# A change to a kernel

A Trainium2 kernel in raw Bass. Each change is traced through the code before it is run; then its result is given, and at the end why.

## The inputs

From the reference program:

~~~python
D_MODEL = 1024
BATCH = 1
SEQ = 512
DEPTH = 2
DEC_BATCH = 8
DEC_SEQ = 1
PAST_LEN = 4096
PAGE_SIZE = 128
A_HEADS = 8
A_NOPE = 64
A_ROPE = 32
A_V = 64
A_Q_LORA = 384
A_KV_LORA = 256
ROPE_BASE = 10000.0
ATT_BLOCK = 128
SM_SCALE = (A_NOPE + A_ROPE) ** -0.5
B_HEADS = 4
B_DK = 128
B_DV = 128
B_CHUNK = 16
C_WIDTH = D_MODEL
C_KERNEL = 3
D_FF = ((8 * D_MODEL // 3 + 127) // 128) * 128
RMS_EPS = 1e-6
N_AB_LAYERS = (DEPTH + 1) // 2
N_C_LAYERS = DEPTH // 2
AB_SPLITS = (A_Q_LORA, A_KV_LORA, A_ROPE, B_HEADS * B_DK, B_HEADS * B_DK, B_HEADS * B_DV, B_HEADS * B_DV)
AB_IN = A_Q_LORA + A_KV_LORA + A_ROPE + 2 * B_HEADS * B_DK + 2 * B_HEADS * B_DV
AB_MIX = A_HEADS * A_V + B_HEADS * B_DV
kernel_name = 'hybrid_mla_hgrn2_shortconv_macaron_step'
_drawn_inputs = setup_inputs
def setup_inputs(seed: int = 0) -> dict:
    key = jax.random.key(seed)
    ks = jax.random.split(key, 24)
    f32 = jnp.float32
    n_pages = PAST_LEN // PAGE_SIZE
    n_pool = (DEC_BATCH * n_pages * 5) // 4
    def w(k, shape, fan_in):
        return jax.random.normal(k, shape, f32) * (fan_in ** -0.5)
    def gain(k, shape):
        return 1.0 + 0.05 * jax.random.normal(k, shape, f32)
    page_table = jax.random.permutation(ks[6], n_pool)[:DEC_BATCH * n_pages].reshape(DEC_BATCH, n_pages).astype(jnp.int32)
    return {
        'x_prompt': jax.random.normal(ks[0], (BATCH, SEQ, D_MODEL), f32),
        'x_sample': jax.random.normal(ks[1], (DEC_BATCH, DEC_SEQ, D_MODEL), f32),
        'cache_ckv': jax.random.normal(ks[2], (N_AB_LAYERS, n_pool, PAGE_SIZE, A_KV_LORA), f32),
        'cache_kpe': jax.random.normal(ks[3], (N_AB_LAYERS, n_pool, PAGE_SIZE, A_ROPE), f32),
        'state_hgrn': 0.5 * jax.random.normal(ks[4], (N_AB_LAYERS, DEC_BATCH, B_HEADS, B_DK, B_DV), f32),
        'state_conv': jax.random.normal(ks[5], (N_C_LAYERS, DEC_BATCH, C_KERNEL - 1, C_WIDTH), f32),
        'page_table': page_table,
        'norm_g': gain(ks[7], (DEPTH, 3, D_MODEL)),
        'final_norm_g': gain(ks[8], (D_MODEL,)),
        'w_ffn_gate': w(ks[9], (DEPTH, 2, D_MODEL, D_FF), D_MODEL),
        'w_ffn_up': w(ks[10], (DEPTH, 2, D_MODEL, D_FF), D_MODEL),
        'w_ffn_down': w(ks[11], (DEPTH, 2, D_FF, D_MODEL), D_FF),
        'w_in_ab': w(ks[12], (N_AB_LAYERS, D_MODEL, AB_IN), D_MODEL),
        'g_q_lora': gain(ks[13], (N_AB_LAYERS, A_Q_LORA)),
        'g_kv_lora': gain(ks[14], (N_AB_LAYERS, A_KV_LORA)),
        'w_uq': w(ks[15], (N_AB_LAYERS, A_Q_LORA, A_HEADS * (A_NOPE + A_ROPE)), A_Q_LORA),
        'w_ukv': w(ks[16], (N_AB_LAYERS, A_KV_LORA, A_HEADS * (A_NOPE + A_V)), A_KV_LORA),
        'hgrn_lower_bound': 0.1 * jax.random.normal(ks[17], (DEPTH + 1, B_HEADS * B_DK), f32),
        'g_hgrn_out': gain(ks[18], (N_AB_LAYERS, B_DV)),
        'w_out_ab': w(ks[19], (N_AB_LAYERS, AB_MIX, D_MODEL), AB_MIX),
        'w_in_c': w(ks[20], (N_C_LAYERS, D_MODEL, 3 * C_WIDTH), D_MODEL),
        'w_conv_c': w(ks[21], (N_C_LAYERS, C_KERNEL, C_WIDTH), C_KERNEL),
        'w_out_c': w(ks[22], (N_C_LAYERS, C_WIDTH, D_MODEL), C_WIDTH),
    }
def setup_inputs(seed=0):
    import zlib
    import numpy as np
    out = dict(_drawn_inputs(seed))
    spreads = {}
    factors = {'cache_ckv': 2.826, 'cache_kpe': 5.191, 'g_q_lora': 8.0}
    for name, (base, spread) in spreads.items():
        noise = np.random.default_rng([zlib.crc32(name.encode()), seed]).standard_normal(out[name].shape)
        drawn = base * np.exp(spread * noise) if base else spread * noise
        out[name] = jnp.asarray(drawn.astype(out[name].dtype))
    for name, factor in factors.items():
        out[name] = (out[name] * factor).astype(out[name].dtype)
    return out
~~~

## The kernel

This version passes the check below. Parts that the changes do not touch are left out, as marked.

~~~python
from contextlib import ExitStack
import numpy as np
import concourse.bass as bass
from concourse import mybir
from concourse.alu_op_type import AluOpType as ALU
F32 = mybir.dt.float32
F32R = mybir.dt.float32r
I32 = mybir.dt.int32
ACT = mybir.ActivationFunctionType
AX = mybir.AxisListType
P = 128
D_MODEL, SEQ, BATCH_D, D_FF = 1024, 512, 8, 2816
NP_TOK = SEQ
NT = SEQ + BATCH_D
HALF = NT // 2
KC = D_MODEL // P
FC = D_FF // P
HEADS, NOPE, ROPE, VDIM, Q_LORA, KV_LORA = 8, 64, 32, 64, 384, 256
QC, CC = Q_LORA // P, KV_LORA // P
BH, DK = 4, 128
CHUNK = 16
PAGE, PAGES, POOL = 128, 32, 320
# ... lines 23 to 25 left out
UNIT = 8 * P
# ... lines 27 to 31 left out
Z_Q, Z_G, Z_F, Z_I, Z_CQ, Z_CKV, Z_KPE = 0, 4, 8, 12, 16, 19, 21
# ... lines 33 to 44 left out
BLOCKS = SEQ // P
CH_BLK = P // CHUNK
GRP = 4
# ... lines 48 to 55 stand in the diff
WINDOW = 3 * (G_ROWS - HEADS) + 2 * HEADS
assert N_UNITS % 3 == 0
READS = {"ffn0": 0, "ab": 1, "ffn1": 2, "ffn2": 3, "c": 4, "ffn3": 5}
FFN_NO = {"ffn0": 0, "ffn1": 1, "ffn2": 2, "ffn3": 3}
C_IDENT, C_ONES, C_ROPE, C_CAUSAL, C_INTRA, C_CHUNK, C_EPS, C_SEL, C_W = 0, 128, 256, 776, 904, 1032, 1040, 1041, 1057
G_NORM, G_FINAL, G_Q, G_KV, G_LB, G_OUT, G_CONV, G_W = 0, 48, 56, 59, 61, 73, 74, 98
def build(nc, dram):
    ctx = ExitStack()
    with ctx:
        sems = {}
        def S(name):
            if name not in sems:
                sems[name] = ctx.enter_context(nc.semaphore(name))
            return sems[name]
        top = [(nc.sbuf_base + 31) // 32 * 32]
# ... lines 71 to 76 left out
        TOK = NT * 4
# ... lines 78 to 81 left out
        at_t = top[0]
        t1, t2, t3, acc = [tile(n, [P, NT]) for n in ("t1", "t2", "t3", "acc")]
        r = tile("r", [P, NT])
        cst = tile("cst", [P, C_W])
# ... lines 86 to 91 stand in the diff
        at_h = top[0]
        h_hi = tile("h_hi", [P, KC, NT], F32R)
        h_lo = tile("h_lo", [P, KC, NT], F32R)
        at_a = top[0]
        a_hi = tile("a_hi", [P, FC, NT], F32R)
        a_lo = tile("a_lo", [P, FC, NT], F32R)
        at_e = top[0]
        def tiles_at(start, *specs):
            out = []
            for name, shape, *dt in specs:
                out.append(tile(name, shape, dt[0] if dt else F32, offset=start))
                start += (int(np.prod(shape[1:])) * 4 + 31) // 32 * 32
            assert start <= nc.sbuf_usable_end, (name, start, nc.sbuf_usable_end)
            return out
# ... lines 106 to 109 left out
        v_blk = tiles_at(at_a + 26 * TOK, ("v_blk0", [P, CH_BLK, P]), ("v_blk1", [P, CH_BLK, P]))
        o_fac, = tiles_at(at_a + 26 * TOK, ("o_fac", [P, BH, NT]))
        q_t, k_t, v_t, prob, prob_t = tiles_at(at_a, ("q_t", [P, HEADS, NT]), ("k_t", [P, HEADS, SEQ]),
                                               ("v_t", [P, BLOCKS, HEADS * VDIM]), ("prob", [P, 10, P]), ("prob_t", [P, 10, P]))
        cq_hi, cq_lo, ckv_hi, ckv_lo, squares = tiles_at(
            at_h, ("cq_hi", [P, QC, NT], F32R), ("cq_lo", [P, QC, NT], F32R), ("ckv_hi", [P, CC, NT], F32R),
            ("ckv_lo", [P, CC, NT], F32R), ("squares", [P, 4, NT]))
        st0, st1, v_diag, s_tmp = tiles_at(at_h + 10 * TOK, ("st0", [P, BH, P]), ("st1", [P, BH, P]),
# ... lines 118 to 146 stand in the diff
        p_t = [p_t0, p_t1]
        s_fin, = tiles_at(at_t, ("s_fin", [P, BH, P]))
        w_uk, = tiles_at(at_t, ("w_uk", [NOPE, HEADS, KV_LORA]))
        v_ext, c_tail, c_last = tiles_at(at_a, ("v_ext", [P, 2 + NT]), ("c_tail", [P, KC, 2]), ("c_last", [P, KC, BATCH_D]))
        bank = [ctx.enter_context(nc.psum_tensor(f"bank{i}", [P, 512], F32)) for i in range(8)]
        ident = cst[:, C_IDENT:C_IDENT + P]
# ... lines 153 to 179 left out
        def multiply(slot, g, hi, lo, k0, chunks, first, last, wait_chunk=None):
            for hf in range(2):
                out = pair(g, hf)
                for c in range(chunks):
# ... lines 184 to 189 left out
                    mm = nc.tensor.matmul(out, wl, xh, start=False, stop=last and c == chunks - 1)
# ... lines 191 to 213 left out
        def chunk_act(res, d, dd, split=True):
            for hf in range(2):
# ... lines 216 to 222 left out
                to = acc if isinstance(d, int) and d == 0 else t2
# ... lines 224 to 226 left out
        def chunk_dve(res, d, dd, split=True):
# ... lines 228 to 254 left out
        def at(static, moving=0):
            return (static, static + moving)
        def over(eng, peel, total, per, body, tail=0):
# ... lines 258 to 269 left out
            return 3 if name == LAST else 0
        def o_block(h, b):
            return slice(b * P, (b + 1) * P)
# ... lines 273 to 292 stand in the diff
                with sp.Fori(0, (n_end - n_first) // 3) as i:
                    for k in range(3):
                        sp.wait_ge(S("w_lo_done"), 3 * i + (n_first + k - 2))
                        sp.dma_start(raw[k][:].rearrange("p c m -> p (c m)"), dram["w"][3 * i + (n_first + k)]) \
                            .then_inc(S(f"w_loaded{k}"), 16)
            sp.dma_start(x[:], dram["x"]).then_inc(S("x_loaded"), 16)
            sp.dma_start(gain[:], dram["gain"]).then_inc(S("gain_loaded"), 16)
            for n in range(3):
                sp.dma_start(raw[n][:].rearrange("p c m -> p (c m)"), dram["w"][n]).then_inc(S(f"w_loaded{n}"), 16)
            sp.dma_start(cst[:], dram["cst"]).then_inc(S("cst_loaded"), 16)
# ... lines 303 to 312 stand in the diff
                sp.dma_start(dram["y"][:, n], x[:, n, :]).then_inc(S("y_stored"), 16)
            sp.wait_ge(S("y_stored"), 16 * KC)
        @block.gpsimd
        def _(pool):
            for i in range(2):
                pool.memset(att[i][:], 0.0).then_inc(S("att_zeroed"), 1)
            pool.dma_start(conv_st[:], dram["conv_st"]).then_inc(S("conv_st_loaded"), 16)
            pool.wait_ge(S("conv_st_loaded"), 16)
            pool.dma_start(dram["conv_s"][:, :, 0, :], conv_st[:, :, 1, :]).then_inc(S("conv_old_stored"), 16)
            pool.wait_ge(S("drained"), 2 * (G0["ab"] + 1))
            pool.dma_start(t3[:, 0:SEQ], dram["scan"]).then_inc(S("scan_loaded"), 16)
# ... lines 324 to 327 left out
            for b in range(BATCH_D):
# ... lines 329 to 333 left out
                pool.dma_start(st[b % 2][:], dram["state"][b]).then_inc(S(f"st_loaded{b % 2}"), 16)
                if b >= 1:
                    pool.wait_ge(S("s_new"), b)
                    pool.dma_start(dram["state_s"][b - 1], st[(b - 1) % 2][:]).then_inc(S(f"st_stored{(b - 1) % 2}"), 16)
                if b == 0:
                    pool.wait_ge(S("final_kept"), BH)
                    pool.dma_start(dram["state_p"], s_fin[:]).then_inc(S("s_fin_stored"), 16)
            pool.wait_ge(S("s_new"), BATCH_D)
# ... lines 342 to 355 stand in the diff
            pool.dma_start(dram["conv_s"][:, :, 1, :], c_last[:]).then_inc(S("conv_s_stored"), 16)
            for name in ("ckv", "k_pe", "s_fin", "conv_old", "conv_p", "conv_s"):
                pool.wait_ge(S(f"{name}_stored"), 16)
            for i in range(2):
                pool.wait_ge(S(f"st_stored{i}"), 16 * BATCH_D // 2)
        @block.scalar
        def _(act):
# ... lines 363 to 468 left out
            def qkv():
# ... lines 470 to 475 left out
                for h in range(HEADS):
                    act.activation(k_t[NOPE:NOPE + ROPE, h, :], k_pe[NOPE:NOPE + ROPE, 0:SEQ], ACT.Copy).then_inc(S("k_kept"), 1)
                for h in range(HEADS):
                    act.wait_ge(S("k_done"), h + 1)
                    act.activation(k_t[0:NOPE, h, :], bank[h % 4][0:NOPE, :], ACT.Copy).then_inc(S("k_kept"), 1)
# ... lines 481 to 498 stand in the diff
                        act.wait_ge(S("max_scaled"), i + 1)
                        if b == 0 and i:
                            act.wait_ge(S("p_transposed"), 3 * i)
                        act.activation(prob[:, tri(b):tri(b + 1), :].rearrange("p a k -> p (a k)"), score_at[b], ACT.Exp,
                                       bias=mx_p[:, 1, b:b + 1], scale=SM_SCALE, accum_out=sum_p[:, 0, b:b + 1]) \
# ... lines 504 to 512 left out
                    if t == 15:
                        rows = slice(i % 2 * VDIM, (i % 2 + 1) * VDIM)
                        act.wait_ge(S("o_a_mm"), i + 1)
                        act.activation(m_hi[rows, i // 2, 0:SEQ], bank[4][rows, :], ACT.Copy).then_inc(S("oa_hi_done"), 1)
                def softmax(i, d):
# ... lines 518 to 528 left out
                    if d == 6:
# ... lines 530 to 532 left out
                        act.activation(p_t[i % 2][:, :, :, 0:HEADS], p_turned, ACT.Copy).then_inc(S("p_hi_kept"), 1)
                        act.activation(p_own[i % 2][0:1, 0:HEADS], bank[3][0:1, 256:256 + HEADS], ACT.Copy).then_inc(S("p_hi_kept"), 1)
                    if d == 10:
                        act.wait_ge(S("self_turned"), i + 1)
                        if i:
                            act.wait_ge(S("pv_done"), i)
                        act.activation(self_row[0:1, :], bank[3][0:1, 0:CC * P], ACT.Copy).then_inc(S("self_kept"), 1)
# ... lines 540 to 553 stand in the diff
                    act.activation(m_hi[rows, i // 2, SEQ:NT], bank[0][rows, i * BATCH_D:(i + 1) * BATCH_D], ACT.Copy) \
                        .then_inc(S("oa_hi_done"), 1)
            def conv():
# ... lines 557 to 596 left out
        def _(dve):
# ... lines 598 to 715 left out
            def hgrn():
# ... lines 717 to 728 left out
                for m in range(BH * BLOCKS):
                    h, b = divmod(m, BLOCKS)
                    dve.wait_ge(S("state_mm"), m + 1)
                    for c in range(CH_BLK):
                        e = CH_BLK * m + c
                        kv = bank[4 + c // 4][:, (c % 4) * P:(c % 4 + 1) * P]
                        to = s_ring[:, (e + 1) % (2 * CH_BLK), :]
# ... lines 736 to 788 left out
            def qkv():
# ... lines 790 to 811 left out
                for t in range(BLOCKS):
                    if t < BLOCKS - 1:
                        dve.wait_ge(S("v_mm"), t + 1)
                    else:
                        dve.wait_ge(S("half_done"), 2 * (U0["ukv"] + UKV_UNITS))
                    dve.tensor_copy(v_t[:, t, :], bank[4 + t][:]).then_inc(S("v_kept"), 1)
# ... lines 818 to 843 stand in the diff
                        dve.wait_ge(S("s_mm"), i + 1)
                        s = score_at[b]
                        dve.tensor_tensor(s[:, b * P:(b + 1) * P], s[:, b * P:(b + 1) * P], causal, ALU.add).then_inc(S("s_masked"), 1)
                        dve.wait_ge(S("s_masked"), BLOCKS * i + b + 1)
                        dve.reduce_max(mx_p[:, 0, b:b + 1], s, AX.X).then_inc(S("max_taken"), 1)
                    if t == 4:
                        dve.wait_ge(S("max_taken"), BLOCKS * (i + 1))
                        if i:
                            dve.wait_ge(S("p_exp"), BLOCKS * i)
                        dve.tensor_scalar(mx_p[:, 1, :], mx_p[:, 0, :], -SM_SCALE, None, ALU.mult).then_inc(S("max_scaled"), 1)
# ... lines 854 to 860 left out
                    if t == 15:
                        rows = slice(i % 2 * VDIM, (i % 2 + 1) * VDIM)
# ... lines 863 to 892 left out
                def result(i, e):
                    if e == JOBS_SEQ:
# ... lines 895 to 898 left out
                        dve.tensor_scalar(o_sb[0:2 * HEADS, :], bank[2][0:2 * HEADS, 0:CC * P], inv[i % 2][0:2 * HEADS, :], None, ALU.mult) \
                            .then_inc(S("o_sb_kept"), 1)
                    if e == JOBS_SEQ + 5:
                        dve.wait_ge(S("o_turned"), i + 1)
                        dve.tensor_copy(o_lat[:, :, :, i], bank[3][:, 0:CC * HEADS].rearrange("p (c h) -> p c h", c=CC)).then_inc(S("o_lat_ready"), 1)
# ... lines 904 to 919 stand in the diff
                    rows = slice(i % 2 * VDIM, (i % 2 + 1) * VDIM)
                    dve.wait_ge(S("oa_hi_done"), 2 * HEADS)
                    dve.tensor_tensor(m_lo[rows, i // 2, SEQ:NT], bank[0][rows, i * BATCH_D:(i + 1) * BATCH_D],
                                      m_hi[rows, i // 2, SEQ:NT], ALU.subtract).then_inc(S("oa_lo_done"), 1)
# ... lines 924 to 980 left out
            for k in range(3):
                dve.tensor_tensor(lb[:, k, :], logit[k], lb[:, 3, :], ALU.subtract).then_inc(S("lb_step"), 1)
            for d in range(KC):
# ... lines 984 to 989 stand in the diff
            dve.tensor_tensor(lb[:, 3, :], lb[:, 3, :], lb[:, 2, :], ALU.add).then_inc(S("lb_step"), 1)
            dve.wait_ge(S("lb_step"), 5)
# ... lines 992 to 1014 left out
        def _(pe):
            mm = nc.tensor.matmul
# ... lines 1017 to 1075 left out
            def ab_in():
                in_columns("ab", AB_UNITS, Z_PEEL, 3)
                g0 = G0["ab"]
                for k, chunks in enumerate((range(QC), range(QC, QC + CC))):
# ... lines 1080 to 1082 left out
                    for hf in range(2):
                        for c in chunks:
                            sq = squares[:, c, half[hf]] if c < 4 else acc[:, half[hf]]
                            last = mm(bank[6 + hf][:, 0:HALF], ones, sq, start=c == chunks[0], stop=c == chunks[-1])
                        last.then_inc(S("cq_summed"), 1)
            def hgrn():
# ... lines 1089 to 1101 left out
                for m in range(BH * BLOCKS):
# ... lines 1103 to 1106 left out
                    for k in range(2):
                        last = mm(bank[4 + k][:], kdv[m % 2][:, 0, :], v_blk[m % 2][:, 4 * k:4 * k + 4, :], start=True, stop=True)
# ... lines 1109 to 1118 left out
                    for c in range(1 if b == 0 else 0, CH_BLK):
# ... lines 1120 to 1122 left out
                        cols = slice(b * P + c * CHUNK, b * P + (c + 1) * CHUNK)
                        last = mm(out[:, c * CHUNK:(c + 1) * CHUNK], s_ring[:, e % (2 * CH_BLK), :], qe[:, h, cols],
# ... lines 1125 to 1128 left out
                for b in range(BATCH_D):
# ... lines 1130 to 1134 left out
                    for h in range(BH):
                        at_o = h * BATCH_D + b
                        last = mm(bank[6][:, at_o:at_o + 1], st[b % 2][:, h, :], z[:, Z_Q + h, SEQ + b:SEQ + b + 1], start=True, stop=True)
# ... lines 1138 to 1142 left out
            def qkv():
# ... lines 1144 to 1146 left out
                for h in range(HEADS):
# ... lines 1148 to 1150 left out
                    for hf in range(2):
                        out = pair(g0 + h, hf)
                        for c in range(QC):
# ... lines 1154 to 1158 left out
                            last = mm(out, wl, xh, start=False, stop=c == QC - 1)
# ... lines 1160 to 1168 left out
                for h in range(HEADS):
                    if h >= 4:
                        pe.wait_ge(S("k_kept"), HEADS + h - 3)
                    for c in range(CC):
# ... lines 1173 to 1175 left out
                        last = mm(out, w[c][1][:, h, :], xh, start=False, stop=c == CC - 1)
                    last.then_inc(S("k_done"), 1)
                for t in range(BLOCKS):
                    tok = slice(t * P, (t + 1) * P)
                    for c in range(CC):
# ... lines 1181 to 1184 left out
                        last = mm(out, xh, wl, start=False, stop=c == CC - 1)
                        if t == BLOCKS - 1:
                            one.then_inc(S("half_done"), 1)
                            last.then_inc(S("half_done"), 1)
                    if t < BLOCKS - 1:
                        last.then_inc(S("v_mm"), 1)
            def attention():
# ... lines 1192 to 1238 stand in the diff
                        if i:
                            pe.wait_ge(S("o_sb_kept"), i)
                    pe.wait_ge(S("c_lo_done"), n + 1)
                    for j in range(JOB):
                        g, page = divmod(JOB * e + j, GRP)
                        for moving in (hi, lo):
                            last = mm(out, p_t[i % 2][:, page, g, :], moving[:, j, 0:KV_LORA], start=e == 0 and j == 0 and moving is hi, stop=False)
                    last.then_inc(S("job_done"), 1)
# ... lines 1247 to 1249 left out
                def prompt(i, t):
                    if t == 0:
                        if i:
                            pe.wait_ge(S("pt_kept"), 3 * i)
                        for b in range(BLOCKS):
                            last = mm(score_at[b], q_t[0:NOPE + ROPE, i, b * P:(b + 1) * P], k_t[0:NOPE + ROPE, i, 0:(b + 1) * P],
                                      start=True, stop=True)
                        last.then_inc(S("s_mm"), 1)
                    if t == 10:
                        pe.wait_ge(S("p_ready"), BLOCKS * (i + 1))
                        for e in range(10):
                            last = nc.tensor.transpose(bank[5 + e // 4][:, (e % 4) * P:(e % 4 + 1) * P], prob[:, e, :], ident)
                            if e in (3, 7, 9):
                                last.then_inc(S("p_transposed"), 1)
                    if t == 14:
# ... lines 1265 to 1268 left out
                        for b in range(BLOCKS):
                            for k in range(b + 1):
                                last = mm(bank[4][:, b * P:(b + 1) * P], v_t[:, k, vals], prob_t[:, tri(b) + k, :], start=k == 0, stop=k == b)
                        last.then_inc(S("o_a_mm"), 1)
                def softmax(i, d):
                    if d == 2:
# ... lines 1275 to 1279 left out
                        mm(bank[3][0:1, 0:G_ROWS], mx[0:G_ROWS, :], ident[0:G_ROWS, 0:G_ROWS], start=True, stop=True).then_inc(S("mx_turned"), 1)
                    if d == 3:
                        pe.wait_ge(S("mx_copied"), i + 1)
                        mm(bank[3][0:G_ROWS, 64:65], mx_rep[0:1, :], ones[0:1, 0:1], start=True, stop=True).then_inc(S("mx_spread"), 1)
                    if d == 5:
                        pe.wait_ge(S("s_exp"), i + 1)
                        for j in range(GRP):
                            nc.tensor.transpose(bank[3][:, j * G_ROWS:(j + 1) * G_ROWS], p_all[0:G_ROWS, j * P:(j + 1) * P], ident[0:G_ROWS, 0:G_ROWS])
                        nc.tensor.transpose(bank[3][0:1, 256:320], p_all[0:G_ROWS, GRP * P:GRP * P + 1], ident[0:G_ROWS, 0:G_ROWS])
                        mm(bank[3][0:2 * HEADS, 320:321], sel[0:G_ROWS, :], row_sum[0:G_ROWS, :], start=True, stop=True).then_inc(S("p_turned"), 1)
# ... lines 1290 to 1296 stand in the diff
                        pe.wait_ge(S("o_sb_kept"), i + 1)
                        pe.wait_ge(S("self_kept"), min(i + 2, BATCH_D))
                        for c in range(CC):
                            last = mm(bank[3][:, c * HEADS:(c + 1) * HEADS], o_sb[0:2 * HEADS, c * P:(c + 1) * P], sel[0:2 * HEADS, 0:HEADS],
                                      start=True, stop=True)
                        last.then_inc(S("o_turned"), 1)
                for k in range(S_JOBS + LAG):
# ... lines 1304 to 1315 left out
                for i in range(HEADS):
                    pr_heads = slice(i // 2 * 2, i // 2 * 2 + 2)
                    for c in range(CC):
                        last = mm(bank[0][:, i * BATCH_D:(i + 1) * BATCH_D], w_uv[:, c, pr_heads, :].rearrange("p h v -> p (h v)"),
# ... lines 1320 to 1349 left out
def ffn_units(i, l, s):
    gate, up = (units(i[n][l, s]) for n in ("w_ffn_gate", "w_ffn_up"))
    both = np.stack([gate, up], axis=1).reshape(-1, P, UNIT)
# ... lines 1353 to 1358 left out
def lay_out(i):
    w_in = i["w_in_ab"][0]
    cuts = np.cumsum([Q_LORA, KV_LORA, ROPE, BH * DK, BH * DK, BH * DK])
    c_q, c_kv, k_pe, q_b, f_b, i_b, g_b = np.split(w_in, cuts, axis=1)
# ... lines 1363 to 1390 left out
    cst[96:128, C_ROPE:C_ROPE + NT] = np.concatenate([-sin, sin])
    t = np.arange(P)
    cst[:, C_CAUSAL:C_CAUSAL + P] = np.where(t[None, :] <= t[:, None], 0.0, NEG)
    cst[:, C_INTRA:C_INTRA + P] = (t[:, None] <= t[None, :]) & (t[:, None] // CHUNK == t[None, :] // CHUNK)
    cst[:, C_CHUNK:C_CHUNK + CH_BLK] = t[:, None] // CHUNK == np.arange(CH_BLK)[None, :]
    cst[:, C_EPS] = EPS
    cst[:, C_SEL:C_SEL + 2 * HEADS] = t[:, None] % HEADS == np.arange(2 * HEADS)[None, :] % HEADS
# ... lines 1398 to 1406 stand in the diff
        "pages": i["page_table"].reshape(1, -1).astype(np.int32),
        "state": i["state_hgrn"][0].transpose(0, 2, 1, 3),
        "conv_st": by_chunk(i["state_conv"][0]).transpose(0, 3, 2, 1),
        "w_uk": w_ukv[:, :, :NOPE].transpose(2, 1, 0), "w_uv": w_ukv[:, :, NOPE:].reshape(CC, P, HEADS, VDIM).transpose(1, 0, 2, 3),
    }
OUTS = {"y": (P, KC, NT), "ckv": (P, CC, NT), "k_pe": (ROPE, NT), "state_p": (P, BH, P), "state_s": (BATCH_D, P, BH, P),
        "conv_p": (P, KC, 2), "conv_s": (P, KC, 2, BATCH_D)}
def kernel(**inputs):
# ... lines 1415 to 1419 left out
    dram = {k[3:]: nc.dram_tensor(k, a.shape, mybir.dt.from_np(a.dtype), kind="ExternalInput").ap() for k, a in arrays.items()}
    for k, shape in OUTS.items():
        dram[k] = nc.dram_tensor(f"out_{k}", shape, F32, kind="ExternalOutput").ap()
    build(nc, dram)
    got = run_bass_kernel_spmd(nc, [arrays], core_ids=[0]).results[0]
    y, ckv, k_pe, state_p, state_s, conv_p, conv_s = (got[f"out_{k}"] for k in OUTS)
    y = y.transpose(2, 1, 0).reshape(NT, D_MODEL)
    ckv = ckv.transpose(2, 1, 0).reshape(NT, KV_LORA)
    k_pe = k_pe.T
# ... lines 1429 to 1433 left out
~~~

## The check

Each version is built for the chip and then run in the instruction-level simulator with its race detector on. The run must end, and the outputs must be finite and agree with the reference within bounds. A version can fail by a data race, a semaphore race, a deadlock, NaN or inf, wrong values, a read of memory that it has not written, or a refusal by the build. The simulator fills memory that was never written with NaN and refuses most reads of bytes that still belong to an earlier tile.

## Change 1, to the kernel above

~~~diff
--- before.py
+++ after.py
@@ -48,8 +48,10 @@
 N_GRP = PAGES // GRP
 G_ROWS = N_GRP * HEADS
 JOB = 2
-S_W = 2 * P + ROPE
-RING, SPLITS = 6, 3
+SK = 3
+SR = (KV_LORA + ROPE) // SK
+S_W = SK * P
+S_RING, V_RING, HI_RING = 6, 6, 5
 JOBS_SEQ = PAGES // JOB
 S_JOBS = BATCH_D * JOBS_SEQ
 LAG = JOBS_SEQ + 7
@@ -86,6 +88,7 @@
         gain = tile("gain", [P, G_W])
         pages = tile("pages", [1, BATCH_D * PAGES], I32)
         conv_st = tile("conv_st", [P, KC, 2, BATCH_D])
+        at_kpe = top[0]
         k_pe = tile("k_pe", [P, NT])
         rope_r = tile("rope_r", [P, NT])
         lb = tile("lb", [P, 4, BH])
@@ -118,29 +121,32 @@
                                            ("v_diag", [P, BH, P]), ("s_tmp", [P, BH, P]))
         st = [st0, st1]
         ckv, = tiles_at(at_h + 14 * TOK, ("ckv", [P, CC, NT]))
-        rings = tiles_at(at_h, *[(f"s_raw{i}", [P, JOB, S_W]) for i in range(RING)],
-                         *[(f"v_raw{i}", [P, JOB, KV_LORA]) for i in range(RING)],
-                         ("self_row", [P, CC * P]), ("o_sb", [P, CC * P]), ("mx_p", [P, 2, BLOCKS]), ("sum_p", [P, 2, BLOCKS]),
+        rings = tiles_at(at_h, *[(f"s_raw{i}", [P, JOB, S_W]) for i in range(S_RING)],
+                         *[(f"v_raw{i}", [P, JOB, KV_LORA]) for i in range(V_RING)],
+                         ("o_sb", [P, CC * P]), ("mx_p", [P, 2, BLOCKS]), ("sum_p", [P, 2, BLOCKS]),
                          ("mx", [P, 1]), ("mx_row", [P, HEADS]), ("mx_rep", [P, G_ROWS]), ("shift", [P, 1]),
                          ("row_sum", [P, 1]), ("inv0", [P, 1]), ("inv1", [P, 1]), ("own", [P, BATCH_D]),
                          ("p_own0", [P, 2 * HEADS]), ("p_own1", [P, 2 * HEADS]))
-        s_raw, v_raw = rings[:RING], rings[RING:2 * RING]
-        self_row, o_sb, mx_p, sum_p, mx, mx_row, mx_rep, shift, row_sum, inv0, inv1, own, p_own0, p_own1 = rings[2 * RING:]
-        assert (2 * RING * JOB * P * 2 + RING * JOB * ROPE) * 4 < 14 * TOK
+        s_raw, v_raw = rings[:S_RING], rings[S_RING:S_RING + V_RING]
+        o_sb, mx_p, sum_p, mx, mx_row, mx_rep, shift, row_sum, inv0, inv1, own, p_own0, p_own1 = rings[S_RING + V_RING:]
+        s_lo_at = tiles_at(at_h, *[(f"s_rest{i}", [P, JOB, S_W], F32R) for i in range(S_RING)],
+                           *[(f"v_rest{i}", [P, JOB, KV_LORA], F32R) for i in range(V_RING)])
+        rest = {raw_tile.name: lo_tile for raw_tile, lo_tile in zip(rings, s_lo_at)}
+        assert (S_RING * JOB * S_W + (V_RING - 1) * JOB * KV_LORA) * 4 < 14 * TOK and at_h + 16 * TOK == at_a
         inv, p_own = [inv0, inv1], [p_own0, p_own1]
         w_uv, = tiles_at(at_h, ("w_uv", [P, CC, HEADS, VDIM]))
         s_ring, kdv0, kdv1, att0, att1, decay = tiles_at(
             at_e, ("s_ring", [P, 2 * CH_BLK, P]), ("kdv0", [P, 2, P]), ("kdv1", [P, 2, P]), ("att0", [P, P]),
             ("att1", [P, P]), ("decay", [P, BH, SEQ // CHUNK]))
         kdv, att = [kdv0, kdv1], [att0, att1]
-        c_parts = tiles_at(at_e, *[(f"c_{part}{i}", [P, JOB, S_W], F32R) for i in range(2) for part in ("hi", "lo")],
-                           ("q_win", [P, CC + GRP, WINDOW], F32R))
-        q_win = c_parts.pop()
-        more = tiles_at(at_a + (HEADS * (NT + SEQ + BLOCKS * VDIM) + 20 * P) * 4, ("c_hi2", [P, JOB, S_W], F32R), ("c_lo2", [P, JOB, S_W], F32R),
-                        ("q_s", [P, BATCH_D, CC + GRP, HEADS]), ("o_lat", [P, CC, HEADS, BATCH_D]))
-        q_s, o_lat = more[2:]
-        assert at_a + 28 * TOK >= at_a + (HEADS * (NT + SEQ + BLOCKS * VDIM) + 20 * P + 2 * JOB * S_W + 64 * HEADS) * 4
-        c_hi, c_lo = c_parts[0::2] + [more[0]], c_parts[1::2] + [more[1]]
+        c_hi0, c_hi1, c_hi2, q_win = tiles_at(at_e, ("c_hi0", [P, JOB, S_W], F32R), ("c_hi1", [P, JOB, S_W], F32R),
+                                              ("c_hi2", [P, JOB, S_W], F32R), ("q_win", [P, 2, SK, WINDOW], F32R))
+        c_hi4, ckv_s = tiles_at(at_kpe, ("c_hi4", [P, JOB, S_W], F32R), ("ckv_s", [P, CC, BATCH_D]))
+        c_hi3, self_row, q_s, q_own, o_lat = tiles_at(
+            at_a + (HEADS * (NT + SEQ + BLOCKS * VDIM) + 20 * P) * 4, ("c_hi3", [P, JOB, S_W], F32R), ("self_row", [P, CC * P]),
+            ("q_s", [P, BATCH_D, SK, HEADS]), ("q_own", [P, BATCH_D, CC, HEADS]), ("o_lat", [P, CC, HEADS, BATCH_D]))
+        assert 4 * (HEADS * (NT + SEQ + BLOCKS * VDIM) + 20 * P + JOB * S_W + (CC + SK * HEADS // 16) * P + 2 * P) <= 28 * TOK
+        c_hi = [c_hi0, c_hi1, c_hi2, c_hi3, c_hi4]
         s_all, s_lo, p_all, p_t0, p_t1 = tiles_at(
             at_t, ("s_all", [P, GRP * P + 1]), ("s_lo", [P, GRP * P]), ("p_all", [P, GRP * P + 1]),
             ("p_t0", [P, GRP, N_GRP, 2 * HEADS], F32R), ("p_t1", [P, GRP, N_GRP, 2 * HEADS], F32R))
@@ -273,20 +279,42 @@
         def tri(b):
             return b * (b + 1) // 2
         score_at = [bank[5][:, 0:P], bank[5][:, P:3 * P], bank[6][:, 0:3 * P], bank[7][:, 0:4 * P]]
+        HB = HEADS * BATCH_D
+        Q_S_STEPS = SK + 2
         def s_job(k):
             return k + max(0, k - LAG)
         def v_job(k):
             return k + min(S_JOBS, k + LAG + 1)
-        def load_pages(eng, kind, slots, lo, width, number):
-            for k in range(S_JOBS):
-                if k >= RING:
-                    eng.wait_ge(S("c_lo_done"), number(k - RING) + 1)
-                for j in range(JOB):
-                    at_page = k * JOB + j
-                    page = eng.value_load(pages[0:1, at_page:at_page + 1], min_val=0, max_val=POOL - 1)
-                    eng.dma_start(slots[k % RING][:, j, :],
-                                  dram["cache"][bass.ds(page, 1), :, lo:lo + width].rearrange("a p w -> (a p) w")) \
-                        .then_inc(S(f"{kind}_loaded{k % RING}"), 16)
+        def place(kind, k):
+            if kind == "s":
+                return "s", s_raw, k, s_job
+            if k % 4 == 3:
+                return "u", v_raw[4:], k // 4, lambda m: v_job(4 * m + 3)
+            return "v", v_raw[:4], k // 4 * 3 + k % 4, lambda m: v_job(m // 3 * 4 + m % 3)
+        def slot_of(kind, k):
+            _, slots, m, _ = place(kind, k)
+            return slots[m % len(slots)]
+        def rest_of(kind, k):
+            return rest[slot_of(kind, k).name]
+        def load_job(eng, kind, k, page_numbers):
+            name, slots, m, number = place(kind, k)
+            ring = len(slots)
+            if m >= ring:
+                eng.wait_ge(S("job_done"), number(m - ring) + 1)
+            rows, lo, width = (SR, 0, S_W) if kind == "s" else (PAGE, SR * S_W, KV_LORA)
+            for j in range(JOB):
+                eng.dma_start(slots[m % ring][0:rows, j, :],
+                              dram["cache"][bass.ds(page_numbers[j], 1), lo:lo + rows * width].rearrange("a (p w) -> (a p) w", w=width)) \
+                    .then_inc(S(f"{name}_loaded{m % ring}"), 16)
+        def pages_loaded(eng, kind, k):
+            name, slots, m, _ = place(kind, k)
+            ring = len(slots)
+            eng.wait_ge(S(f"{name}_loaded{m % ring}"), 16 * JOB * (m // ring + 1))
+        def page_numbers(eng, k, jobs):
+            _, values = nc.values_load_multi_w_load_instructions(
+                pages[0:1, k * JOB:(k + jobs) * JOB], engines=[eng.engine], min_val=0, max_val=POOL - 1,
+                skip_runtime_bounds_check_because="DVE has clamped the entries to the pool")
+            return [values[JOB * e:JOB * (e + 1)] for e in range(jobs)]
         @block.sync
         def _(sp):
             def stream(n_first, n_end):
@@ -303,10 +331,18 @@
             sp.dma_start(pages[:], dram["pages"]).then_inc(S("pages_loaded"), 16)
             n_cache = -(-(U0["ab_out"] + 3) // 3) * 3
             stream(3, n_cache)
-            sp.wait_ge(S("pages_loaded"), 16)
+            sp.wait_ge(S("pages_ready"), 1)
             sp.wait_ge(S("v_kept"), BLOCKS)
             sp.wait_ge(S("k_done"), HEADS)
-            load_pages(sp, "s", s_raw, 0, S_W, s_job)
+            for k in range(S_JOBS + LAG):
+                if k < S_JOBS:
+                    if k % 4 == 0:
+                        numbers = page_numbers(sp, k, 4)
+                    load_job(sp, "s", k, numbers[k % 4])
+                if k >= LAG and (k - LAG) % 4 == 3:
+                    if k - LAG < 8:
+                        sp.wait_ge(S("ckv_s_kept"), 1)
+                    load_job(sp, "v", k - LAG, page_numbers(sp, k - LAG, 1)[0])
             stream(n_cache, N_UNITS)
             for n in range(KC):
                 sp.wait_ge(S("y_ready"), n + 1)
@@ -342,14 +378,17 @@
             pool.dma_start(dram["state_s"][BATCH_D - 1], st[1][:]).then_inc(S("st_stored1"), 16)
             pool.wait_ge(S("q_ready"), 2 * HEADS)
             pool.dma_start(w_uk[:], dram["w_uk"]).then_inc(S("w_uk_loaded"), 16)
-            pool.memset(q_s[:], 0.0).then_inc(S("q_s_cleared"), 1)
             pool.memset(q_win[:].bitcast(F32), 0.0).then_inc(S("att_cleared"), 1)
             for b in range(2):
                 pool.memset(p_own[b][:], 0.0).then_inc(S("att_cleared"), 1)
-            pool.wait_ge(S("pages_loaded"), 16)
+            pool.wait_ge(S("pages_ready"), 1)
             pool.wait_ge(S("v_kept"), BLOCKS)
             pool.wait_ge(S("k_done"), HEADS)
-            load_pages(pool, "v", v_raw, S_W, KV_LORA, v_job)
+            for k in range(S_JOBS):
+                if k % 4 == 0:
+                    numbers = page_numbers(pool, k, 3)
+                if k % 4 < 3:
+                    load_job(pool, "v", k, numbers[k % 4])
             pool.dma_start(w_uv[:], dram["w_uv"]).then_inc(S("w_uv_loaded"), 16)
             pool.wait_ge(S("conv_kept"), 2 * KC)
             pool.dma_start(dram["conv_p"], c_tail[:]).then_inc(S("conv_p_stored"), 16)
@@ -481,18 +520,21 @@
                 for u in range(UKV_UNITS):
                     prefetch(U0["ukv"] + u)
             def attention():
-                def split(kind, slots, width, k, n):
-                    act.wait_ge(S(f"{kind}_loaded{k % RING}"), 16 * JOB * (k // RING + 1))
-                    if n >= SPLITS:
-                        act.wait_ge(S("job_done"), n - SPLITS + 1)
-                    act.activation(c_hi[n % SPLITS][:, :, 0:width], slots[k % RING][:], ACT.Copy).then_inc(S("c_hi_done"), 1)
+                def split(kind, rows, width, k, n):
+                    pages_loaded(act, kind, k)
+                    if n >= HI_RING:
+                        act.wait_ge(S("job_done"), n - HI_RING + 1)
+                    if n == HI_RING - 1:
+                        act.wait_ge(S("own_mm"), 1)
+                        act.wait_ge(S("k_pe_stored"), 16)
+                    act.activation(c_hi[n % HI_RING][0:rows, :, 0:width], slot_of(kind, k)[0:rows], ACT.Copy).then_inc(S("c_hi_done"), 1)
                 def queries(i):
                     if i == 0:
                         act.wait_ge(S("att_cleared"), 3)
-                        act.wait_ge(S("q_s_ready"), 1 + GRP)
-                    else:
-                        act.wait_ge(S("job_done"), s_job(JOBS_SEQ * i - 1) + 1)
-                    act.activation(q_win[:, :, G_ROWS - HEADS:G_ROWS], q_s[:, i], ACT.Copy).then_inc(S("q_win_hi"), 1)
+                        act.wait_ge(S("q_s_ready"), Q_S_STEPS)
+                    if i >= 2:
+                        act.wait_ge(S("job_done"), s_job(JOBS_SEQ * (i - 1) - 1) + 1)
+                    act.activation(q_win[0:SR, i % 2, :, G_ROWS - HEADS:G_ROWS], q_s[0:SR, i], ACT.Copy).then_inc(S("q_win_hi"), 1)
                 def prompt(i, t):
                     if 5 <= t < 9:
                         b = t - 5
@@ -540,14 +582,14 @@
                 queries(0)
                 for k in range(S_JOBS + LAG):
                     if k < S_JOBS:
-                        split("s", s_raw, S_W, k, s_job(k))
+                        split("s", SR, S_W, k, s_job(k))
                         prompt(*divmod(k, JOBS_SEQ))
                     if k >= LAG:
-                        split("v", v_raw, KV_LORA, k - LAG, v_job(k - LAG))
+                        split("v", PAGE, KV_LORA, k - LAG, v_job(k - LAG))
                     if JOBS_SEQ <= k < S_JOBS + JOBS_SEQ:
                         softmax(k // JOBS_SEQ - 1, k % JOBS_SEQ + 1)
-                    if k % JOBS_SEQ == 0 and 0 < k < S_JOBS:
-                        queries(k // JOBS_SEQ)
+                    if k % JOBS_SEQ == 9 and k // JOBS_SEQ + 1 < BATCH_D:
+                        queries(k // JOBS_SEQ + 1)
                 for i in range(HEADS):
                     rows = slice(i % 2 * VDIM, (i % 2 + 1) * VDIM)
                     act.wait_ge(S("os_a_mm"), 1)
@@ -818,26 +860,30 @@
                 for u in range(UKV_UNITS):
                     prefetch(U0["ukv"] + u)
             def attention():
-                dve.wait_ge(S("q_s_cleared"), 1)
                 dve.wait_ge(S("q_lat_mm"), 1)
-                dve.tensor_copy(q_s[:, :, 0:CC, :].rearrange("p b c h -> p c h b"),
-                                bank[1][:, 0:CC * HEADS * BATCH_D].rearrange("p (c h b) -> p c h b", c=CC, h=HEADS)) \
+                for c in range(SK):
+                    rows = slice(0, min(SR, KV_LORA - c * SR))
+                    dve.tensor_copy(q_s[rows, :, c, :].rearrange("p b h -> p h b"),
+                                    bank[1][rows, c * HB:(c + 1) * HB].rearrange("p (h b) -> p h b", h=HEADS)).then_inc(S("q_s_ready"), 1)
+                dve.tensor_copy(q_s[NOPE:NOPE + ROPE, :, SK - 1, :].rearrange("p b h -> p h b"), q_t[NOPE:NOPE + ROPE, :, SEQ:NT]) \
                     .then_inc(S("q_s_ready"), 1)
-                for j in range(GRP):
-                    dve.tensor_copy(q_s[ROPE * j:ROPE * (j + 1), :, CC + j, :].rearrange("p b h -> p h b"),
-                                    q_t[NOPE:NOPE + ROPE, :, SEQ:NT]).then_inc(S("q_s_ready"), 1)
+                dve.tensor_copy(q_own[:].rearrange("p b c h -> p c h b"),
+                                bank[1][:, SK * HB:(SK + CC) * HB].rearrange("p (c h b) -> p c h b", c=CC, h=HEADS)).then_inc(S("q_s_ready"), 1)
+                dve.wait_ge(S("ckv_stored"), 16)
+                dve.tensor_copy(ckv_s[:], ckv[:, :, SEQ:NT]).then_inc(S("ckv_s_kept"), 1)
                 dve.memset(s_all[0:G_ROWS, GRP * P:GRP * P + 1], NEG).then_inc(S("s_cleared"), 1)
                 dve.wait_ge(S("own_mm"), 1)
                 dve.tensor_copy(own[0:HEADS, :], bank[3][0:HEADS, 0:BATCH_D]).then_inc(S("own_kept"), 1)
                 causal = cst[:, C_CAUSAL:C_CAUSAL + P]
-                def split(slots, width, k, n):
+                def split(kind, rows, width, k, n):
                     dve.wait_ge(S("c_hi_done"), n + 1)
-                    dve.tensor_tensor(c_lo[n % SPLITS][:, :, 0:width], slots[k % RING][:], c_hi[n % SPLITS][:, :, 0:width], ALU.subtract) \
+                    dve.tensor_tensor(rest_of(kind, k)[0:rows], slot_of(kind, k)[0:rows], c_hi[n % HI_RING][0:rows, :, 0:width],
+                                      ALU.subtract) \
                         .then_inc(S("c_lo_done"), 1)
                 def queries(i):
                     dve.wait_ge(S("q_win_hi"), i + 1)
-                    dve.tensor_tensor(q_win[:, :, 2 * G_ROWS - HEADS:2 * G_ROWS], q_s[:, i],
-                                      q_win[:, :, G_ROWS - HEADS:G_ROWS], ALU.subtract).then_inc(S("q_win_ready"), 1)
+                    dve.tensor_tensor(q_win[0:SR, i % 2, :, 2 * G_ROWS - HEADS:2 * G_ROWS], q_s[0:SR, i],
+                                      q_win[0:SR, i % 2, :, G_ROWS - HEADS:G_ROWS], ALU.subtract).then_inc(S("q_win_ready"), 1)
                 def prompt(i, t):
                     if 1 <= t < 5:
                         b = t - 1
@@ -904,16 +950,16 @@
                 queries(0)
                 for k in range(S_JOBS + LAG):
                     if k < S_JOBS:
-                        split(s_raw, S_W, k, s_job(k))
+                        split("s", SR, S_W, k, s_job(k))
                         prompt(*divmod(k, JOBS_SEQ))
                     if k >= LAG:
-                        split(v_raw, KV_LORA, k - LAG, v_job(k - LAG))
+                        split("v", PAGE, KV_LORA, k - LAG, v_job(k - LAG))
                     if JOBS_SEQ <= k < S_JOBS + JOBS_SEQ:
                         softmax(k // JOBS_SEQ - 1, k % JOBS_SEQ + 1)
                     if k >= LAG + JOBS_SEQ:
                         result((k - LAG) // JOBS_SEQ - 1, (k - LAG) % JOBS_SEQ + JOBS_SEQ)
-                    if k % JOBS_SEQ == 0 and 0 < k < S_JOBS:
-                        queries(k // JOBS_SEQ)
+                    if k % JOBS_SEQ == 9 and k // JOBS_SEQ + 1 < BATCH_D:
+                        queries(k // JOBS_SEQ + 1)
                 for e in range(JOBS_SEQ, JOBS_SEQ + 6):
                     result(BATCH_D - 1, e)
                 for i in range(HEADS):
@@ -984,6 +1030,8 @@
                 chunk_dve(0, d, d)
             for n in range(3):
                 split_lo(n)
+            dve.wait_ge(S("pages_loaded"), 16)
+            dve.tensor_scalar(pages[:], pages[:], 0, POOL - 1, ALU.max, ALU.min).then_inc(S("pages_ready"), 1)
             dve.wait_ge(S("lb_exp"), 1)
             dve.tensor_tensor(lb[:, 3, :], lb[:, 0, :], lb[:, 1, :], ALU.add).then_inc(S("lb_step"), 1)
             dve.wait_ge(S("lb_step"), 4)
@@ -1192,47 +1240,44 @@
                 pe.wait_ge(S("w_uk_loaded"), 16)
                 pe.wait_ge(S("k_kept"), 2 * HEADS)
                 pe.wait_ge(S("q_ready"), 2 * HEADS)
-                for c in range(CC):
+                for n, (c, width) in enumerate([(c, SR) for c in range(SK)] + [(c, P) for c in range(CC)]):
                     for h in range(HEADS):
-                        at_q = (c * HEADS + h) * BATCH_D
-                        last = mm(bank[1][:, at_q:at_q + BATCH_D], w_uk[:, h, c * P:(c + 1) * P], q_t[0:NOPE, h, SEQ:NT],
-                                  start=True, stop=True)
+                        cols = slice(c * width, min((c + 1) * width, KV_LORA))
+                        last = mm(bank[1][0:cols.stop - cols.start, n * HB + h * BATCH_D:n * HB + (h + 1) * BATCH_D], w_uk[:, h, cols],
+                                  q_t[0:NOPE, h, SEQ:NT], start=True, stop=True)
                 last.then_inc(S("q_lat_mm"), 1)
-                pe.wait_ge(S("q_s_ready"), 1 + GRP)
+                pe.wait_ge(S("q_s_ready"), Q_S_STEPS)
+                pe.wait_ge(S("ckv_s_kept"), 1)
                 for b in range(BATCH_D):
                     out = bank[3][0:HEADS, b:b + 1]
                     for c in range(CC):
-                        mm(out, q_s[:, b, c, :], ckv[:, c, SEQ + b:SEQ + b + 1], start=c == 0, stop=False)
-                    last = mm(out, q_s[NOPE:NOPE + ROPE, b, CC + 2, :], k_pe[NOPE:NOPE + ROPE, SEQ + b:SEQ + b + 1], start=False, stop=True)
+                        mm(out, q_own[:, b, c, :], ckv_s[:, c, b:b + 1], start=c == 0, stop=False)
+                    last = mm(out, q_s[NOPE:NOPE + ROPE, b, SK - 1, :], k_pe[NOPE:NOPE + ROPE, SEQ + b:SEQ + b + 1], start=False, stop=True)
                 last.then_inc(S("own_mm"), 1)
                 pe.wait_ge(S("v_kept"), BLOCKS)
                 def scores(k):
                     i, e = divmod(k, JOBS_SEQ)
                     n = s_job(k)
                     g, at_c = e // 2, e % 2 * JOB * P
-                    hi, lo = c_hi[n % SPLITS], c_lo[n % SPLITS]
+                    hi, lo = c_hi[n % HI_RING], rest_of("s", k)
                     if e == 0:
                         pe.wait_ge(S("q_win_ready"), i + 1)
                         if i == 1:
-                            pe.wait_ge(S("q_s_ready"), 1 + GRP)
+                            pe.wait_ge(S("q_s_ready"), Q_S_STEPS)
                         if i >= 2:
                             pe.wait_ge(S("s_added"), i - 1)
                     pe.wait_ge(S("c_lo_done"), n + 1)
                     win = slice((G_ROWS - HEADS) - HEADS * g, (G_ROWS - HEADS) - HEADS * g + P)
                     out = bank[i % 2][:, at_c:at_c + JOB * P].rearrange("p (j t) -> p j t", j=JOB)
-                    for c in range(CC):
-                        for x_part, moving in enumerate((hi, lo)):
-                            mm(out, q_win[:, c, win], moving[:, :, c * P:(c + 1) * P], start=e == 0 and c == 0 and x_part == 0, stop=False)
-                    for q in range(GRP):
-                        rows = slice(ROPE * q, ROPE * (q + 1))
+                    for c in range(SK):
                         for moving in (hi, lo):
-                            last = mm(out[:, :, rows], q_win[:, CC + q, win], moving[:, :, CC * P:S_W], start=False,
-                                      stop=e == JOBS_SEQ - 1 and q == GRP - 1 and moving is lo)
+                            last = mm(out, q_win[0:SR, i % 2, c, win], moving[0:SR, :, c * P:(c + 1) * P],
+                                      start=e == 0 and c == 0 and moving is hi, stop=e == JOBS_SEQ - 1 and c == SK - 1 and moving is lo)
                     last.then_inc(S("job_done"), 1)
                 def values(k):
                     i, e = divmod(k, JOBS_SEQ)
                     n = v_job(k)
-                    hi, lo = c_hi[n % SPLITS], c_lo[n % SPLITS]
+                    hi, lo = c_hi[n % HI_RING], rest_of("v", k)
                     out = bank[2][0:2 * HEADS, 0:KV_LORA]
                     if e == 0:
                         pe.wait_ge(S("p_t_ready"), 2 * i + 2)
@@ -1290,7 +1335,7 @@
                     if d == 9:
                         pe.wait_ge(S("p_t_ready"), 2 * i + 2)
                         for c in range(CC):
-                            last = nc.tensor.transpose(bank[3][0:1, c * P:(c + 1) * P], ckv[:, c, SEQ + i:SEQ + i + 1], ident)
+                            last = nc.tensor.transpose(bank[3][0:1, c * P:(c + 1) * P], ckv_s[:, c, i:i + 1], ident)
                         last.then_inc(S("self_turned"), 1)
                 def result(i, e):
                     if e == JOBS_SEQ + 4:
@@ -1398,9 +1443,8 @@
     scan = np.broadcast_to((np.arange(SEQ) % CHUNK != 0).astype(np.float32), (P, SEQ))
     x = np.concatenate([i["x_prompt"].reshape(SEQ, D_MODEL), i["x_sample"].reshape(BATCH_D, D_MODEL)])
     lat = i["cache_ckv"][0]
-    lat_t = lat.reshape(POOL, PAGE, CC, P).transpose(0, 3, 2, 1).reshape(POOL, P, CC * PAGE)
-    keys = i["cache_kpe"][0].reshape(POOL, GRP, ROPE, ROPE).transpose(0, 1, 3, 2).reshape(POOL, P, ROPE)
-    cache = np.concatenate([lat_t, keys, lat], axis=2)
+    both = np.concatenate([lat, i["cache_kpe"][0]], axis=2).reshape(POOL, PAGE, SK, SR).transpose(0, 3, 2, 1)
+    cache = np.concatenate([both.reshape(POOL, -1), lat.reshape(POOL, -1)], axis=1)
     w_ukv = i["w_ukv"][0].reshape(KV_LORA, HEADS, NOPE + VDIM)
     return {
         "x": by_chunk(x).transpose(0, 2, 1), "w": w, "gain": gain, "cst": cst, "scan": scan, "cache": cache,
~~~

### Trace

1. The hunks in order.
 - Constants: SK=3, SR=96, S_W=384; rings 6 (s), 6 (v), 5 (hi).
 - `at_kpe` is taken before `k_pe`.
 - Tiles: wider s_raw, `rest` tiles aliasing the raws, no c_lo, `self_row` moved, new c_hi3, c_hi4, `ckv_s`, `q_own`, two-slot `q_win`.
 - Loaders: `place`, `load_job`, `page_numbers`; semaphores v/u/s_loaded, `job_done`, `pages_ready`.
 - sync loads all s jobs and every fourth v job; pool loads the other v jobs and no longer clears `q_s`.
 - scalar: `split`, `queries`.
 - vector: five `q_s_ready` steps, `ckv_s_kept`, in-place lo, page clamp.
 - tensor: `q_own` products in bank 1, own scores from `ckv_s`, three-chunk scores.
 - Host: cache layout.

2. Layout at at_h, with TOK = 2080. s_raw takes 6*3072 = 18432, v_raw ends at 30720, o_sb at 31744, mx_p at 31776, sum_p at 31808, mx and mx_row at 31872, mx_rep at 32128, shift to own at 32288, and p_own1 at 32416. `ckv` occupies 29120 to 33280, so v_raw5 and all the small tiles now lie in it. The assert gives 18432+10240 = 28672 < 29120, and 16*TOK = 33280 is at_a. Who still reads `ckv`? PE now reads `ckv_s`. DVE waits `ckv_stored` 16, copies, and only then writes mx_p and own. The scalar sum_p write follows `max_scaled`. v_raw5 is first filled at job 7, behind `ckv_s_kept`.

3. One writer remains: `pool.memset(p_own[b][:], 0.0)`, bytes 32288 to 32416, which is chunk 1 tokens 272 to 304 of `ckv`. These are not the sample columns 512 to 519, so the `ckv_s` values are safe. Is the store of `ckv` finished by then? No `ckv_stored` wait stands before the memset in the printed lines. The store's issue is in left-out lines. Pool does wait for `s_new` 8, which follows state loads from its own queue, but the Trainium skill's DMA page says that the same queue is no substitute for a wait on a DMA's completion semaphore. This stays open as a possible race. The passing code already loads v_raw4 (old bytes 22016 to 24064) over st1 (22848 to 24896) with its store outstanding and no printed wait. So either an unseen wait exists or the check accepts one queue's order. If the latter holds and the store is on pool's queue, `st_loaded` to `s_new` covers this memset too.

4. The at_a area. c_hi3 starts at word 12864 (byte 51456) and ends at 54528; self_row ends at 55552, q_s at 56320, q_own at 56832, o_lat at 57344. The limit is 58240. The assert's own sum is 14272 words, 57088 bytes, 256 bytes short of the true end, but both fit. At at_e, three c_hi take 9216 and q_win 2*3*184*4 = 4416, the same 13632 end as before.

5. at_kpe: c_hi4 is 3072 bytes over k_pe (2080) and part of rope_r; ckv_s is at 3072 to 3136, inside rope_r. The first c_hi4 write is n=4, after `own_mm` and `k_pe_stored` 16. `own_mm` needs `ckv_s_kept`, which needs `ckv_stored`; none needs c_hi4, so no cycle. The ckv_s write follows `q_lat_mm`, hence `k_kept` 16 and `q_ready` 16, past the rotary work.

6. Query contents. c=0,1 write rows 0:96 and c=2 rows 0:64, since min(96, 256-192) = 64; rows 64:96 come from q_t 64:96 on the same partitions. Every byte of q_s[0:96] is written, so losing the clear leaves no hole. Increments are 3+1+1 = 5 = Q_S_STEPS. Bank 1 uses (3+2)*64 = 320 columns, inside one 2 KiB bank. Each product is start and stop in one, so clearing bits harms nothing. q_own gets all 128 rows.

7. Host layout: `both` is (POOL, 96, 3, 128), so row r, column c*128+t is feature 96c+r; flat 36864 = SR*S_W is where the v part begins. This matches q_s, with features 256 to 287 at c=2, rows 64 to 95.

8. Score window: hi columns 56:64, lo 120:128. With g=0 the window starts at 56 and output rows are 0:8 and 64:72; with g=7 it starts at 0, rows 56:64 and 120:128. Start comes only at e=0, c=0, hi; e=1 lands on cleared bits and overwrites, as the PSUM page of the Trainium skill states for trn2. Stop is at e=15, c=2, lo.

9. q_win slots: queries(1) at k=9 uses slot 1, cleared before `att_cleared` 3. queries(2) at k=25 waits for s_job(15)+1 = 16, the last reader of slot 0. queries(7) at k=105 waits for s_job(95)+1 = 168. DVE follows `q_win_hi` i+1, and PE waits `q_win_ready` i+1.

10. Rings. s job 6 waits for s_job(0)+1 = 1. v jobs 0,1,2,4 are m=0..3 in v_raw0..3; job 5 is m=4 and waits for v_job(0)+1. Jobs 3 and 7 fill v_raw4 and v_raw5; job 11 (u, m=2) waits v_job(3)+1. Each semaphore has one issuer, and a slot's 32 per trip is complete before its next trip, because `job_done` follows the split. DVE subtracts in place after `c_hi_done`, so the scalar read precedes it; PE waits `c_lo_done` n+1 before reading `rest`.

11. Could sync stall? At k=26 it waits for s_job(20), then `ckv_s_kept`, then loads v job 3, needed later at v_job(3). At k=150 it only loads v job 127, waiting v_job(119). Progress is always behind earlier jobs.

12. c_hi: n=5 waits `job_done` 1; v writes 128 rows by 256, s 96 rows by 384, and each reader uses the same extent. w_uv (4096 bytes over s_raw0 and s_raw1) follows pool's job 126: m=95 waits v_job(121)+1 = 250, above s_job(127) = 231. Closed.

13. Pages: DVE clamps after `pages_loaded`, and both loaders wait `pages_ready`. Values to 319 survive fp32 exactly. sync issues the page load before stream(3), so no cycle.

14. Forecast: the arithmetic, rings and layouts hold. The riskiest new access is the p_own memset over `ckv`; its closing line would be unseen, or the `s_new` chain behind pool's own queue. The same queue assumption already carries the passing code, so a pass is more likely, with a data race as the main alternative.

Verdict before the run: it passes the check (chance of passing: 70 in 100).

### Result

The version passed the check.

## Why change 1 passed

A near version failed with a data race:

~~~text
RaceCondition: Single-core race (core 0)
READ(sb_k_pe_68) without proper synchronization with prior op WRITE(sb_c_hi4_149) which is Activation instruction #348, but this READ is only synchronized with Activation instructions through #342.
Prior Instruction I-5542 : ACT Activation wait:S[s_loaded4]>=32 out=[dt.float32r@sb_c_hi4_149_set:[[768, 96], [1, 768]]] in=[dt.float32@sb_s_raw4_105_set:[[768, 96], [1, 768]], 0, 1, 0] func=ActivationFunctionType.Copy  update:S[c_hi_done]++1
[cut]
~~~

From that version to this one:

~~~diff
--- before.py
+++ after.py
@@ -525,4 +525,7 @@
                     if n >= HI_RING:
                         act.wait_ge(S("job_done"), n - HI_RING + 1)
+                    if n == HI_RING - 1:
+                        act.wait_ge(S("own_mm"), 1)
+                        act.wait_ge(S("k_pe_stored"), 16)
                     act.activation(c_hi[n % HI_RING][0:rows, :, 0:width], slot_of(kind, k)[0:rows], ACT.Copy).then_inc(S("c_hi_done"), 1)
                 def queries(i):
~~~

The version puts `c_hi4` at `at_kpe`: 2 × 384 × 4 = 3072 bytes, covering all 2080 bytes of `k_pe` and part of `rope_r`. The late readers of `k_pe` that the printed lines show are the scalar engine's copies into `k_t`, which `own_mm` covers through tensor's `k_kept` wait, tensor's own-token scores, and the store to DRAM, of which only the `k_pe_stored` waits are printed. `c_hi4` is first written at n = 4. Only there, under `if n == HI_RING - 1:`, scalar waits `own_mm` 1, incremented by the last own-score product, and `k_pe_stored` 16, the store's full count. The `job_done` wait starts at n = 5 and cannot protect this first use.

The near version lacks exactly these lines. Its message names the pair of tiles: Activation instruction #348 writes `sb_c_hi4_149` from `s_raw4`, and a READ of `sb_k_pe_68` is ordered only with Activation through #342. The reader's own line is cut, but it is likely the own-score matmul.

The rule comes from the message and code: a new alias must be ordered after every outstanding reader of the old bytes. For the store, the Trainium skill's DMA page adds that only the full semaphore count shows completion. `ckv_s` holds the later-needed `ckv` columns. Neither `own_mm` nor `k_pe_stored` needs anything that scalar issues after these waits, so no cycle forms. A chip run was not run.

The trace in hindsight. Step 5 decided it: it placed `c_hi4` over `k_pe` and named both closing waits, the very lines the near version lacks. Step 3's doubt about the `p_own` memset over `ckv` rested on left-out lines and on a guess about queue order; the pass shows that the checker found no race there, but neither why nor what the chip would do. Step 14 named that memset the riskiest access, while the near failure lay in step 5. Step 5's "past the rotary work" also leans on left-out lines.

To carry over. When a ring slot is laid over a still-live tile, check the slot's first write separately: the ring's recycling wait covers only later trips, so every remaining reader of the old tile, DMA store included, must be ordered before that first write.
